# Two transformer blocks with attention, pooling and feed-forward branches

A Trainium2 kernel in raw Bass, and a series of changes to it. Each change is traced through the code, then its result is given.

Each operation is a `Step` in a `Stream`, which belongs to one engine and owns one semaphore. A step lists the steps it comes after, and `emit` turns each that no earlier wait on the engine covers into `wait_ge` on its stream's semaphore. Each `Ring` hands out buffer slots together with the steps recorded as their last users, so that the next writer of a slot waits for them. `run_jobs` splits each weight matrix into high and low halves in `Wh` and `Wl`, forms a three-term product in one of the `DB` banks and passes it to an evacuation function. Value projections are first copied to the single buffer `vt`; their transposes in `v_evac` are deferred through the list `later`, and `vt_free[0]` holds the last step that read `vt`.

## The inputs

The reference program's inputs, by name, type and shape:

~~~text
x: float32 [1, 1024, 1024]
w_in: float32 [1, 1024, 2304]
pool_w: float32 [1, 4, 128, 128]
pool_scale: float32 [1, 512]
attn_sinks: float32 [1, 8]
w_out: float32 [1, 1024, 1024]
norm_pre: float32 [1, 1024]
norm_post: float32 [1, 1024]
norm1_2: float32 [1, 1024]
w_in_2: float32 [1, 1024, 5128]
forget_bias_2: float32 [1, 8]
rel_bias_2: float32 [1, 8, 257]
w_branch_a_2: float32 [1, 512, 1024]
w_branch_b_2: float32 [1, 512, 1024]
w_out_2: float32 [1, 1024, 1024]
norm2_2: float32 [1, 1024]
w_up_2: float32 [1, 1024, 4096]
w_down_2: float32 [1, 4096, 1024]
final_norm_2: float32 [1024]
~~~

## The kernel

This version passes the check below. Parts that the changes do not touch are left out, as marked.

~~~python
import concourse.bass as bass
from concourse import mybir
from contextlib import ExitStack
F32 = mybir.dt.float32
F32R = mybir.dt.float32r
ALU = mybir.AluOpType
ACT = mybir.ActivationFunctionType
EPS = 1e-6
NEG = -1e30
BIG = 3.0e38
H = 512
TAG = [None]
class Step:
    __slots__ = ("stream", "value", "cost", "emit", "after", "begin", "done", "tag", "urgency")
    def __init__(self, stream, value, cost, emit, after):
        self.stream, self.value, self.cost, self.emit, self.after = stream, value, cost, emit, after
        self.begin = self.done = None
        self.tag = TAG[0]
        self.urgency = stream.urgency
class Stream:
    def __init__(self, plan, engine, name, urgency, unit=1, slack=0):
        self.engine, self.name, self.urgency, self.unit = engine, name, urgency, unit
        self.slack = slack
        self.steps = []
        self.sem = plan.scope.enter_context(plan.nc.semaphore(name))
        plan.streams.append(self)
    def __call__(self, cost, emit, *after):
        flat = []
        for a in after:
            if a is None:
                continue
            if isinstance(a, (list, tuple)):
                flat.extend(x for x in a if x is not None)
            else:
                flat.append(a)
        s = Step(self, self.unit * (len(self.steps) + 1), cost, emit, flat)
        self.steps.append(s)
        return s
class Plan:
    def __init__(self, nc, scope):
        self.nc, self.scope = nc, scope
        self.streams = []
# ... lines 43 to 85 left out
    def emit(self, engine, queue):
        seen = {}
        for st in queue:
            for d in st.after:
                if seen.get(d.stream.name, 0) < d.value:
                    engine.wait_ge(d.stream.sem, d.value)
                    seen[d.stream.name] = d.value
            st.emit(engine).then_inc(st.stream.sem, st.stream.unit)
def delay(source, sink):
    return 260 if sink == "tensor" else 200 if source == "tensor" or source == sink else 140
class Ring:
    def __init__(self, n):
        self.n, self.next, self.users = n, 0, [[] for _ in range(n)]
    def take(self):
        i = self.next % self.n
        self.next += 1
        old, self.users[i] = self.users[i], []
        return i, old
    def free(self, i, *steps):
        self.users[i] = [s for s in steps if s is not None]
def dve(n):
    return 75 + 1.04 * n
def dve2(n):
    return 70 + 0.52 * n
def act(n):
    return 95 + 0.83 * n
def act_exp(n):
    return 280 + 0.83 * n
def pool(n):
    return 240 + 0.85 * n
def two_block_kernel(nc, xt, w1, wo1, w2, wfa, wba, wbb, wo2, wup, wdn, poolw, vec, alibi, relb,
                     consts, out):
    G_PRE, G_POST, G_N1, G_N2, G_FIN, PSC, SINK, FB, RELC = 0, 8, 16, 24, 32, 40, 44, 52, 60
    x1d = nc.dram_tensor("x1_scratch", (2, 128, 8, H), F32, kind="Internal").ap()
    oad = nc.dram_tensor("oa_scratch", (4, 128, 1024), F32, kind="Internal").ap()
    obd = nc.dram_tensor("ob_scratch", (4, 128, 1024), F32, kind="Internal").ap()
    gd = nc.dram_tensor("gate_scratch", (16, 128, 1024), F32, kind="Internal").ap()
    cd = nc.dram_tensor("c_scratch", (64, 128), F32, kind="Internal").ap()
    with ExitStack() as scope:
        P = Plan(nc, scope)
        def sb(stack, name, shape, dt=F32):
            return stack.enter_context(nc.sbuf_tensor(name, shape, dt))
# ... lines 128 to 177 left out
        T = named
        xa, C, y, xb, xe = T["xa"], T["C"], T["y"], T["xb"], T["xe"]
        acc, sq, hb = T["acc"], T["sq"], T["hb"]
        def ps(name):
            return scope.enter_context(nc.psum_tensor(name, [128, H], F32))
        S = [ps("S%d" % i) for i in range(2)]
        TB = [ps("T%d" % i) for i in range(2)]
        PV = ps("PV")
        DB = [ps("D%d" % i) for i in range(3)]
# ... lines 187 to 198 left out
        a_o = Stream(P, "scalar", "act_o", 0)
        a_ev = Stream(P, "scalar", "act_evac", 3)
        a_w = Stream(P, "scalar", "act_weights", 5)
        v_norm = Stream(P, "vector", "dve_norm", 0)
        v_nlo = Stream(P, "vector", "dve_norm_lo", 0)
        v_res = Stream(P, "vector", "dve_residual", 0)
        v_sq = Stream(P, "vector", "dve_squares", 0)
        v_max = Stream(P, "vector", "dve_max", 2)
        v_nrm = Stream(P, "vector", "dve_normalise", 2)
        v_pt = Stream(P, "vector", "dve_pt", 1)
        v_o = Stream(P, "vector", "dve_o", 0)
        v_ev = Stream(P, "vector", "dve_evac", 3)
        v_w = Stream(P, "vector", "dve_weights", 5)
        g_b = Stream(P, "gpsimd", "pool_bias", 1)
        g_n = Stream(P, "gpsimd", "pool_norm", 0)
        g_w = Stream(P, "gpsimd", "pool_weights", 2)
        d_w = [Stream(P, "sync", "dma_w%d" % i, 2, 16) for i in range(3)]
        d_x = [Stream(P, "sync", "dma_x%d" % i, 1, 16) for i in range(8)]
        d_s = [Stream(P, "sync", "dma_spill%d" % i, 0, 16) for i in range(4)]
        d_k = [[[Stream(P, "sync", "dma_k%d%d%d" % (s, half, h), 0, 16) for h in range(2)] for half in range(2)]
               for s in range(2)]
        d_nb = [Stream(P, "sync", "dma_nb%d" % i, 1, 16) for i in range(2)]
        def dma(stream, dst, src, kb, *after):
            return stream(kb * 1024 / 200.0, lambda e: e.dma_start(dst, src), *after)
        def once(name, dst, src, kb, *after):
            return dma(Stream(P, "sync", name, 1, 16), dst, src, kb, *after)
        raw_ring, w_ring = Ring(3), Ring(2)
        on_pool = [False]
        def split(src, dst_hi, dst_lo, waits, *loads_after):
            r, old = raw_ring.take()
            ld = dma(d_w[r], Wr[:, r, :], src, 512, old, *loads_after)
            hi = a_w(act(1024), lambda e: e.copy(dst_hi, Wr[:, r, :]), ld, waits)
            sub = g_w if on_pool[0] else v_w
            lo = sub(2400 if on_pool[0] else dve(1024), lambda e: e.tensor_tensor(
                dst_lo, Wr[:, r, :], dst_hi.bitcast(F32), ALU.subtract), hi, waits)
            raw_ring.free(r, hi, lo)
            return hi, lo
        def weights(src):
            w, old = w_ring.take()
            hi, lo = split(src, Wh[:, w, :], Wl[:, w, :], old)
            return w, hi, lo
        def mm_group(out_ap, terms, waits, cost):
            n = len(terms)
            last = None
            for i in range(0, n, 4):
                part = terms[i:i + 4]
                def emit(e, part=part, i=i):
                    for j, (st, mv, _) in enumerate(part):
                        m = e.matmul(out_ap, st, mv, start=(i + j == 0), stop=(i + j == n - 1))
                    return m
                need = [s for t in part for s in t[2]]
                last = pe(cost * len(part), emit, waits if i == 0 else None, need)
            return last
        def product(wslot, hi, lo, kcount, koff, mh, ml, ready, waits):
            d, old = d_ring.take()
            wh = lambda k: Wh[:, wslot, (koff + k) * 128:(koff + k + 1) * 128]
            wl = lambda k: Wl[:, wslot, (koff + k) * 128:(koff + k + 1) * 128]
            ks = k_order if kcount == 8 else range(kcount)
            terms = [(wh(k), mh(k), ready(k)[0:1] + [hi]) for k in ks]
            terms += [(wh(k), ml(k), ready(k)) for k in ks]
            terms += [(wl(k), mh(k), [lo]) for k in ks]
            return d, mm_group(DB[d][:, :], terms, old, 216)
        k_order = list(range(8))
        h_ready = [[None] * 8 for _ in range(2)]
        h_users = [None, None]
        def proj(job, half):
            w, hi, lo = job
            d, t = product(w, hi, lo, 8, 0, lambda k: Hh[:, half, k, :], lambda k: Hl[:, half, k, :],
                           lambda k: list(h_ready[half][k]), None)
            h_users[half] = t
            return d, t
        later = []
        def flush():
            while later:
                later.pop(0)[1]()
        def run_jobs(order, evac):
            for src, key, halves in order:
                TAG[0] = key
                job = weights(src)
                for half in halves:
                    d, t = proj(job, half)
                    w_ring.free(job[0], t)
                    for x in later:
                        x[0] -= 1
                    while later and later[0][0] <= 0:
                        later.pop(0)[1]()
                    f = evac(key, half, d, t)
                    if f:
                        later.append(list(f))
        def split_to(hi_ap, lo_ap, src, n, waits, after):
            hi = a_norm(act(n), lambda e: e.copy(hi_ap, src), after, waits)
            lo = v_nlo(dve(n), lambda e: e.tensor_tensor(lo_ap, src, hi_ap.bitcast(F32), ALU.subtract),
                       hi, after)
            return hi, lo
        c_ld = once("dma_cst", cst[:, :], consts[:, 0:256], 128)
        loaded = once("dma_vec", vc[:, :], vec, 34)
        nsink = v_norm(dve(8), lambda e: e.tensor_scalar(sm[:, 0:8], vc[:, SINK:SINK + 8], -1.0, None, ALU.mult), loaded)
        hsc = v_norm(dve(4), lambda e: e.tensor_scalar(sm[:, 8:12], vc[:, PSC:PSC + 4], 0.5, None, ALU.mult), loaded)
        mhalf = g_n(300, lambda e: e.memset(sm[:, 12:16], -0.5))
        ms_t = sb(scope, "ms_t", [128, 8])
        rs_t = sb(scope, "rs_t", [128, 8])
        def squares(half, c, src, ready):
            view = src[:, half, 2 * c:2 * c + 2, :].rearrange("p k t -> p (k t)")
            if c == 0:
                s = a_sq(act(1024), lambda e: e.activation(acc[:, :], view, ACT.Square), ready, norm_free)
                norm_free[:] = [s]
            else:
                s = a_sq(act(1024), lambda e: e.activation(sq[:, :], view, ACT.Square), ready, norm_free)
                s = v_sq(dve(1024), lambda e: e.tensor_tensor(acc[:, :], acc[:, :], sq[:, :], ALU.add), s)
                norm_free[:] = [s]
        norm_free = []
        def rstd(half):
            _, old = pv_ring.take()
            ms, rs = ms_t[:, half * 4:half * 4 + 4], rs_t[:, half * 4:half * 4 + 4]
            def sums(e):
                for b in range(4):
                    for c in range(2):
                        m = e.matmul(PV[:, b:b + 1], acc[:, c * H + b * 128:c * H + (b + 1) * 128],
                                     ones[:, 0:1], start=(c == 0), stop=(c == 1))
                return m
            a = pe_norm(8 * 430, sums, norm_free, old, c_ld)
# ... lines 320 to 328 left out
        hb_ring = Ring(2)
        def to_h(half, k, src, gcol, rs, waits=None):
            i, old = hb_ring.take()
            a = v_norm(dve(H), lambda e: e.scalar_tensor_tensor(
                hb[:, i, :], src[:, half, k, :], vc[:, gcol + k:gcol + k + 1], PV[:, :], ALU.mult, ALU.mult),
                rs, old, norm_in, loaded)
            hi = a_norm(act(H), lambda e: e.copy(Hh[:, half, k, :], hb[:, i, :]), a, waits)
            lo = v_nlo(dve(H), lambda e: e.tensor_tensor(Hl[:, half, k, :], hb[:, i, :],
                                                          Hh[:, half, k, :].bitcast(F32), ALU.subtract), hi, waits)
            hb_ring.free(i, hi, lo)
            h_ready[half][k] = [hi, lo]
            return a, lo
# ... lines 341 to 354 left out
        def cols(half):
            return slice(half * H, half * H + H)
        def q_evac(QQ, half, d, t, waits):
            cs, bank = cols(half), DB[d]
            h0 = a_ev(act(H), lambda e: e.activation(QQ(0)[0:64, cs], bank[0:64, :], ACT.Copy, scale=0.125), t, waits)
            h1 = a_ev(act(H), lambda e: e.activation(QQ(1)[64:128, cs], bank[64:128, :], ACT.Copy, scale=0.125), t)
            l0 = v_ev(dve(H), lambda e: e.scalar_tensor_tensor(
                QQ(0)[64:128, cs], bank[0:64, :], 0.125, QQ(0)[0:64, cs].bitcast(F32), ALU.mult, ALU.subtract), h1)
            l1 = v_ev(dve(H), lambda e: e.scalar_tensor_tensor(
                QQ(1)[0:64, cs], bank[64:128, :], 0.125, QQ(1)[64:128, cs].bitcast(F32), ALU.mult, ALU.subtract), h1)
            d_ring.free(d, l1)
            return [h1, l1]
        def k_evac(K, kset, half, d, t, waits):
            cs, bank = cols(half), DB[d]
            r = [slice(0, 64), slice(64, 128)]
            for h in range(2):
                hi = a_ev(act(H), lambda e, h=h: e.copy(K[r[h], h, 0, cs], bank[r[h], :]), t, waits)
            ends = [hi]
            for h in range(2):
# ... lines 374 to 376 left out
                ends.append(dma(d_k[kset][half][h], K[r[1 - h], h, :, cs].bitcast(F32), K[r[h], h, :, cs].bitcast(F32),
                                256, lo, waits))
            d_ring.free(d, lo)
            return ends
        vt_free = [None]
        def v_copy(d, t):
            a = a_ev(act(H), lambda e: e.copy(vt[:, :], DB[d][:, :]), t, vt_free[0])
            d_ring.free(d, a)
            return a
        def v_evac(V, half, ready, waits):
            d, old = d_ring.take()
            def tr(e):
                for b in range(4):
                    m = e.transpose(DB[d][:, b * 128:b * 128 + 128], vt[:, b * 128:b * 128 + 128], ident)
                return m
            t = pe(4 * 109, tr, ready, old)
            vt_free[0] = t
            src = DB[d][:, :].rearrange("p (b h c) -> p b h c", b=4, h=2)
            dst = V[:, :, half * 4:half * 4 + 4, :].rearrange("p h b c -> p b h c")
            hi = a_ev(act(H), lambda e: e.copy(dst[:, :, :, 0:64], src), t, waits)
            lo = v_ev(dve(H), lambda e: e.tensor_tensor(dst[:, :, :, 64:128], src,
                                                        dst[:, :, :, 0:64].bitcast(F32), ALU.subtract), hi, waits)
            d_ring.free(d, lo)
            return [hi, lo]
# ... lines 401 to 407 left out
        def sm_row(i):
            return 32 + 16 * i
# ... lines 410 to 418 left out
            def qk(e):
                for hh in range(2):
                    o = S[si][:, hh * 256 + lo_col:hh * 256 + 256]
                    q = QQs[:, qt % 3, hh, b * 128:b * 128 + 128]
                    ks = slice(b * 128 + 128 - n, b * 128 + 128)
                    e.matmul(o, q, Ks[:, g, 0, ks], start=True, stop=False)
                    m = e.matmul(o, q, Ks[:, g, 1, ks], start=False, stop=True)
                return m
# ... lines 427 to 446 left out
        def swa_back(row):
# ... lines 448 to 452 left out
            lo_col = kbs[0] * 256
            def tr(e):
                for kb in kbs:
                    for hh in range(2):
                        m = e.transpose(TB[ti][:, kb * 256 + hh * 128:kb * 256 + hh * 128 + 128],
                                        SPs[:, pi, hh, kb * 128:kb * 128 + 128], ident)
                return m
# ... lines 460 to 468 left out
            def pv(e):
                todo = [(kb, p) for kb in kbs for p in (ph, pl)]
                for i, (kb, p) in enumerate(todo):
                    m = e.matmul(PV[:, 0:256], Vs[:, g, b - 1 + kb, :], p[:, kb * 256:kb * 256 + 256],
                                 start=(i == 0), stop=(i == len(todo) - 1))
                return m
# ... lines 475 to 481 left out
            ot_free[0] = o
            pv_ring.free(0, o)
            o_done[qt, half] = o
            if b == 7:
                st1["end", qt] = [p, o]
        def attention1(qt):
            for b in range(8):
                swa_back(swa_front(qt, b))
        tg_ring = Ring(2)
        def silu2(d, t):
            i, old = tg_ring.take()
            a = a_ev(act(H), lambda e: e.activation(tg[:, i, :], DB[d][:, :], ACT.Tanh, scale=0.5), t, old)
            s = v_ev(dve(H), lambda e: e.scalar_tensor_tensor(tg[:, i, :], tg[:, i, :], 1.0, DB[d][:, :],
                                                              ALU.add, ALU.mult), a)
            d_ring.free(d, s)
            return i, s
        c_done = {}
        ub, t1, t2, pb, pwt, rcp = (T[n] for n in ("ub", "t1", "t2", "pb", "pwt", "rcp"))
        pool_old = {}
        pb_free = [None, None]
        def ev1(key, half, d, t):
            kind, i = key
            if kind == "k":
                st1["k"][half] = k_evac(Ks, 0, half, d, t, None)
            elif kind == "q":
                old = st1["end", i - 3] if i >= 3 else None
                st1["q"][i, half] = q_evac(lambda h: QQs[:, i % 3, h, :], half, d, t, old)
            elif kind == "v":
                c = v_copy(d, t)
                def later():
                    st1["v"][half] = v_evac(Vs, half, c, None)
                return 1, later
            elif kind == "ag":
                s, st = silu2(d, t)
                ct = C[:, half, 4 + i, :]
                f = v_ev(dve(H), lambda e: e.scalar_tensor_tensor(ct, ct, 0.5, tg[:, s, :], ALU.mult, ALU.mult),
                         st, o_done[i, half])
                tg_ring.free(s, f)
                c_done[half, 4 + i] = f
            elif kind == "u":
                g, w = i, 2 << i
                u = ub[:, g % 2, :]
                if half == 0:
                    z = v_ev(80, lambda e: e.memset(u[:, 0:16], 0.0), attn1_end, pool_old.get((g - 2, 1)))
                else:
                    z = None
                cp = a_ev(act(H), lambda e: e.copy(u[:, 16 + half * H:16 + half * H + H], DB[d][:, :]), t,
                          attn1_end, pool_old.get((g - 2, 1)))
                d_ring.free(d, cp)
                uu = u[:, half * H:half * H + 528]
                bufs = [t1[:, half, :], t2[:, half, :]]
                src, off, last = uu, 0, [cp, z, pool_old.get((g - 1, half))]
                for lv in range(g + 1):
                    dst, sh = bufs[lv % 2], 1 << lv
                    off2 = off + sh
                    last = v_ev(dve(528 - off2), lambda e, dst=dst, src=src, off2=off2, off=off, sh=sh:
                                e.tensor_tensor(dst[:, off2:528], src[:, off2:528], src[:, off:528 - sh], ALU.add), last)
                    src, off = dst, off2
                pt = pb[:, half, :]
                waits = [last, pb_free[half], attn1_end[-1]]
                if half == 0:
                    m = v_ev(90, lambda e: e.tensor_tensor(pt[:, 0:16], src[:, 16:32], rcp[:, g, :], ALU.mult), waits, rc_ld)
                    v_ev(90, lambda e: e.tensor_tensor(pt[:, 0:16], pt[:, 0:16], uu[:, 16:32], ALU.subtract), m)
                    f = v_ev(dve(496), lambda e: e.scalar_tensor_tensor(
                        pt[:, 16:H], src[:, 32:528], 1.0 / w, uu[:, 32:528], ALU.mult, ALU.subtract), last)
                else:
                    f = v_ev(dve(H), lambda e: e.scalar_tensor_tensor(
                        pt, src[:, 16:528], 1.0 / w, uu[:, 16:528], ALU.mult, ALU.subtract), waits)
                pool_old[g, half] = f
                pooled[g, half] = f
            elif kind == "pg":
                g = i
                s, st = silu2(d, t)
                def later():
                    pool_mix(g, half, s, st)
                return 2, later
        def pool_mix(g, half, s, st):
                m, old = d_ring.take()
                mx = pe(858, lambda e: e.matmul(DB[m][:, :], pwt[:, g * 128:g * 128 + 128], pb[:, half, :],
                                                start=True, stop=True), pooled[g, half], old, pw)
                pb_free[half] = mx
                f = v_ev(dve(H), lambda e: e.scalar_tensor_tensor(
                    C[:, half, g, :], DB[m][:, :], sm[:, 8 + g:9 + g], tg[:, s, :], ALU.mult, ALU.mult),
                    mx, st, hsc, norm1_end)
                d_ring.free(m, f)
                tg_ring.free(s, f)
                c_done[half, g] = f
        pooled = {}
        attn1_end = []
        J = lambda lst: [(w1[n], key, halves) for n, key, halves in lst]
        both = [0, 1]
        first = [(12, ("k", 0), [0]), (8, ("q", 0), [0]), (13, ("v", 0), [0]), (9, ("q", 1), [0]),
                 (12, ("k", 0), [1]), (8, ("q", 0), [1]), (13, ("v", 0), [1]), (9, ("q", 1), [1])]
        run_jobs(J(first), ev1)
        flush()
        attention1(0)
        attention1(1)
        run_jobs(J([(10, ("q", 2), both)]), ev1)
        attention1(2)
        run_jobs(J([(11, ("q", 3), both)]), ev1)
        attention1(3)
        run_jobs(J([(14 + i, ("ag", i), both) for i in range(3)]), ev1)
        attn1_end[:] = st1["end", 3] + st1["end", 2]
        pw = once("dma_poolw", pwt[:, :], poolw, 256, attn1_end)
# ... lines 586 to 598 left out
        for half in range(2):
            old = h_users[half]
            for k in k_order:
                h_ready[half][k] = list(split_to(Hh[:, half, k, :], Hl[:, half, k, :], C[:, half, k, :], H,
                                                 old, c_done[half, k]))
        y_ready = {}
        def ev2(n, half, d, t):
            cp = a_ev(act(H), lambda e: e.copy(y[:, half, n, :], DB[d][:, :]), t, h_ready[half][n], h_ready[half][7])
            d_ring.free(d, cp)
            y_ready[half, n] = cp
            if n % 2 == 1:
                squares(half, n // 2, y, [cp] + attn1_end)
        def residual_and_norm(half):
            rs = rstd(half)
            xs = []
            for k in range(8):
                yk, xk = y[:, half, k, :], xb[:, half, k, :]
                a = v_norm(dve(H), lambda e, k=k, yk=yk: e.scalar_tensor_tensor(
                    yk, yk, vc[:, G_POST + k:G_POST + k + 1], PV[:, :], ALU.mult, ALU.mult), rs, y_ready[half, k])
                b = v_res(dve(H), lambda e, yk=yk, xk=xk: e.tensor_tensor(xk, xk, yk, ALU.add), a, xb_ld[half, k // 2])
                xs.append(b)
            pv_ring.free(0, a)
            sp = dma(d_s[half], x1d[half], xb[:, half, :, :], 2048, xs[-1])
            for c in range(4):
                squares(half, c, xb, xs[2 * c + 1])
            rs = rstd(half)
            for k in range(8):
                a, lo = to_h(half, k, xb, G_N1, rs, h_users[half])
            pv_ring.free(0, a)
            return sp, [b, a, lo, h_ready[half][7][0]], xs[-1]
        for half in range(2):
            on_pool[0] = half == 1
            run_jobs([(wo1[n], n, [half]) for n in range(8)], ev2)
            if half == 0:
                x1_spill0, _, y0_end = residual_and_norm(0)
        x1_spill1, norm2_end, y_end = residual_and_norm(1)
        k_order[:] = range(8)
        x_end = norm2_end + [x1_spill0, x1_spill1]
        nb, osb, fat, SP, PTb = T["nb"], T["os"], T["fat"], T["SP"], T["PTb"]
        fT = tg[0:16, :, :].rearrange("p a b -> p (a b)")
        cq, LL, triu = T["cq"], T["LL"], T["triu"]
        tri_ld = once("dma_triu", triu[:, :], consts[:, 320:448], 64, norm2_end)
        f_parts = {}
        def forget_weights():
            r, rold = raw_ring.take()
            w, wold = w_ring.take()
            ld = dma(d_w[r], Wr[:, r, 0:64], wfa, 32, rold)
            src = Wr[:, r, 0:64].rearrange("p (k c) -> p k c", k=8)
            dst = Wh[:, w, 0:128].rearrange("p (k c) -> p k c", k=8)
            hi = a_w(act(64), lambda e: e.copy(dst[:, :, 0:8], src), ld, wold)
            lo = v_w(dve(64), lambda e: e.tensor_tensor(dst[:, :, 8:16], src, dst[:, :, 0:8].bitcast(F32),
                                                        ALU.subtract), hi)
            raw_ring.free(r, hi, lo)
            return w, dst, lo
        def forget_proj(job, half):
            w, Wf, ready = job
            d, old = d_ring.take()
            terms = [(Wf[:, k, :], Hh[:, half, k, :], h_ready[half][k][0:1] + [ready]) for k in range(8)]
            terms += [(Wf[:, k, :], Hl[:, half, k, :], h_ready[half][k]) for k in range(8)]
            t = mm_group(DB[d][0:16, :], terms, old, 216)
            w_ring.free(w, t)
            h_users[half] = t
            c = a_ev(act(H), lambda e: e.copy(fT[:, half * H:half * H + H], DB[d][0:16, :]), t)
            d_ring.free(d, c)
            f_parts[half] = c
        def forget_cumulate():
            _, old = pv_ring.take()
            def tr(e):
                for b in range(8):
                    m = e.transpose(PV[:, b * 16:b * 16 + 16], fT[:, b * 128:b * 128 + 128], cst[0:16, 0:16])
                return m
            t = pe_norm(8 * 109, tr, f_parts[0], f_parts[1], old)
            tg_ring.free(0, t)
            tg_ring.free(1, t)
            ft = fat[:, :, 0:16]
            z, m_, a_ = fat[:, :, 16:24], fat[:, :, 0:8], fat[:, :, 8:16]
            cp = a_sq(act(128), lambda e: e.copy(ft, PV[:, 0:128].rearrange("p (b c) -> p b c", b=8)), t, norm2_end)
            v = v_res(80, lambda e: e.tensor_tensor(z, fat[:, :, 0:8], fat[:, :, 8:16], ALU.add), cp)
            v = v_res(80, lambda e: e.tensor_tensor(z, z, vc[:, FB:FB + 8].unsqueeze(1).broadcast_to([128, 8, 8]),
                                                   ALU.add), v)
            v = v_res(80, lambda e: e.tensor_scalar(m_, z, 0.0, None, ALU.min), v)
            v = v_res(80, lambda e: e.scalar_tensor_tensor(a_, z, 0.0, m_, ALU.max, ALU.subtract), v)
            a = a_sq(300, lambda e: e.activation(a_, a_, ACT.Exp, scale=-1.0), v)
            v = v_res(80, lambda e: e.tensor_scalar(a_, a_, 1.0, None, ALU.add), a)
            a = a_sq(1600, lambda e: e.activation(a_, a_, ACT.Ln), v)
            v = v_res(80, lambda e: e.tensor_tensor(LL[:, :, :], m_.rearrange("p b h -> p h b"),
                                                   a_.rearrange("p b h -> p h b"), ALU.subtract), a)
            L2 = LL[:, :, :].rearrange("p h b -> p (h b)")
            def cum(e):
                e.matmul(PV[:, 0:64], triu[:, :], L2, start=True, stop=True)
                return e.matmul(PV[:, 64:128], ones, L2, start=True, stop=True)
            t = pe_norm(900, cum, v, cp, tri_ld)
            a = a_sq(act(64), lambda e: e.copy(LL[:, :, :], PV[:, 64:128].rearrange("p (h b) -> p h b", h=8)), t)
            for b in range(1, 7):
                v = v_res(80, lambda e, b=b: e.tensor_tensor(LL[:, :, b], LL[:, :, b - 1], LL[:, :, b], ALU.add), a if b == 1 else v)
            c0 = v_res(100, lambda e: e.tensor_copy(cq[:, :, 0:1], PV[:, 0:64].rearrange("p (h b) -> p h b", h=8)[:, :, 0:1]), v)
            c1 = v_res(100, lambda e: e.tensor_tensor(cq[:, :, 1:8], PV[:, 0:64].rearrange("p (h b) -> p h b", h=8)[:, :, 1:8],
                                                     LL[:, :, 0:7], ALU.add), v)
            t = pe_norm(109, lambda e: e.transpose(PV[0:64, 128:256], cq[:, :, :].rearrange("p h b -> p (h b)"), ident), c1)
            a = a_sq(act(128), lambda e: e.activation(triu[0:64, :], PV[0:64, 128:256], ACT.Copy, scale=-1.0), t)
            pv_ring.free(0, a)
            s = dma(d_s[2], cd, triu[0:64, :], 32, a)
            return c1, s
        slot = []
        for par in range(2):
            slot.append({"QQ": T["QQ%d" % par], "K": T["K%d" % par], "V": T["V%d" % par]})
        st2 = {}
        spr2, ptr2, os_ring = Ring(4), Ring(3), Ring(2)
        nb_free = [x_end, x_end]
        cstate = {}
        pair_end = {}
        o_spill = {}
        def head_bias(hd):
            s = hd % 2
            if hd < 8:
                ld = dma(d_nb[s], nb[:, s, :],
                         bass.AP(cd.tensor, hd * 1024, [[0, 128], [1, 1024]]), 512, nb_free[s], cstate["spill"])
                return [ld]
            h = hd - 8
            ld = dma(d_nb[s], nb[:, s, 384:640], relb[h], 128, nb_free[s])
            a = g_b(pool(384), lambda e: e.tensor_copy(nb[:, s, 0:384], vc[:, RELC + h:RELC + h + 1].broadcast_to([128, 384])),
                    nb_free[s], g_b.steps[-1])
            b = g_b(150, lambda e: e.memset(nb[64:128, s, 0:64], NEG), a)
            c = g_b(150, lambda e: e.memset(nb[0:64, s, 576:640], NEG), ld, b)
            return [ld, a, b, c]
        def row_front(hd, qb, bias):
            par, hh = (hd // 2) % 2, hd % 2
            sl = slot[par]
            fox = hd < 8
            k0 = 0 if fox else max(0, qb - 4)
            nk = (qb + 1 - k0) * 128
            pi, pold = spr2.take()
            base = 32 + 8 * pi
            buf = SP[:, pi, 0:nk]
# ... lines 733 to 756 left out
                def qk(e, si=si, a0=a0, a1=a1):
                    q = sl["QQ"][:, hh, qb * 128:qb * 128 + 128]
                    o = S[si][:, 0:a1 - a0]
                    e.matmul(o, q, sl["K"][:, hh, 0, k0 * 128 + a0:k0 * 128 + a1], start=True, stop=False)
                    return e.matmul(o, q, sl["K"][:, hh, 1, k0 * 128 + a0:k0 * 128 + a1], start=False, stop=True)
# ... lines 762 to 775 left out
        def pair_back(hd, j, rows):
# ... lines 777 to 796 left out
            for gi, grp in enumerate(groups):
# ... lines 798 to 800 left out
                for kb, qs in grp:
                    lay.append((kb, qs, off))
                    off += 128 * len(qs)
                def tr(e, lay=lay, ti=ti):
                    for kb, qs, o in lay:
                        for i, q in enumerate(qs):
                            r = rows[q]
                            c0 = (kb - r["k0"]) * 128
                            m = e.transpose(TB[ti][:, o + i * 128:o + i * 128 + 128],
                                            SP[:, r["pi"], c0:c0 + 128], ident)
                    return m
# ... lines 812 to 817 left out
                def pv(e, lay=lay, ph=ph, pl=pl, done=done):
                    i = done
                    for kb, qs, o in lay:
                        for p in (ph, pl):
                            m = e.matmul(PV[:, qs[0] * 128:qs[-1] * 128 + 128], sl["V"][:, hh, kb, :],
                                         p[:, o:o + 128 * len(qs)], start=(i == 0), stop=(i == n_mm - 1))
                            i += 1
                    return m
# ... lines 826 to 833 left out
            o = v_o(dve(256), lambda e: e.tensor_tensor(osb[0:64, oi, :], PV[0:64, 0:256], osb[0:64, oi, :], ALU.add), c)
            pv_ring.free(0, o)
            h = hd % 8
            dst = oad if hd < 8 else obd
            w = dma(d_o[oi], dst[h // 2, hh * 64:hh * 64 + 64, j * 256:j * 256 + 256], osb[0:64, oi, :], 64, o)
            os_ring.free(oi, w)
            o_spill.setdefault((hd // 8, h // 2), {})[oi] = w
            pair_end[hd // 2] = [pp, t]
        d_o = [Stream(P, "sync", "dma_o%d" % i, 0, 16) for i in range(2)]
        def attention2(pair):
            TAG[0] = ("att", pair)
            for hd in (2 * pair, 2 * pair + 1):
                bias = head_bias(hd)
                for j in range(4):
                    pair_back(hd, j, [row_front(hd, 2 * j, bias), row_front(hd, 2 * j + 1, bias)])
        def ev3(key, half, d, t):
            kind, pr = key
            sl = slot[pr % 2]
            if pr == 0:
                old = pool_end
            elif pr == 1:
                old = y_end if kind == "k" else y0_end
            else:
                old = pair_end[pr - 2]
            if kind == "q":
                st2["q", pr, half] = q_evac(lambda h: sl["QQ"][:, h, :], half, d, t, old)
            elif kind == "k":
                st2["k", pr, half] = k_evac(sl["K"], pr % 2, half, d, t, old)
            else:
                c = v_copy(d, t)
                def later():
                    st2["v", pr, half] = v_evac(sl["V"], half, c, old)
                return 1, later
        def w2jobs(pr, halves, kinds="qkv"):
            base = 0 if pr < 4 else 12
            return [(w2[base + {"q": 0, "k": 4, "v": 8}[kd] + pr % 4], (kd, pr), halves) for kd in kinds]
        run_jobs(w2jobs(0, [0]) + w2jobs(1, [0], "qvk"), ev3)
        on_pool[0] = False
        run_jobs(w2jobs(0, [1]), ev3)
        fjob = forget_weights()
        forget_proj(fjob, 0)
        forget_proj(fjob, 1)
        cstate["cq"], cstate["spill"] = forget_cumulate()
        run_jobs(w2jobs(1, [1]), ev3)
        gate_end = {}
        ma_r, ma_x, gb_r, gb_x = (T[n] for n in ("ma_r", "ma_x", "gb_r", "gb_x"))
        ma = lambda n, cs: ma_x[:, n, cs] if n < 1 else ma_r[:, n - 1, cs]
        gbv = lambda n, cs: gb_r[:, n, cs] if n < 1 else gb_x[:, n - 1, cs]
        def gate_place(i):
            return ma if i < 8 else gbv
        def gates(ids, waits=None):
            def ev(i, half, d, t):
                if waits is None:
                    s, old = tg_ring.take()
                    dst = tg[:, s, :]
                else:
                    dst, old = gate_place(i)(i % 8, cols(half)), waits
                a = a_ev(act(H), lambda e: e.activation(dst, DB[d][:, :], ACT.Tanh, scale=0.5), t, old)
                d_ring.free(d, a)
                if waits is None:
                    w = dma(d_g[s], gd[i, :, cols(half)], dst, 256, a)
                    tg_ring.free(s, w)
                    gate_end[i, half] = w
                    gate_spill[s] = w
# ... lines 898 to 914 left out
        o_ready = {}
        def load_o(which, src, waits):
            for i in range(4):
                o_ready[which, i] = split(src[i], oh[:, i, :], ol[:, i, :], waits, list(o_spill[which, i].values()))
        def branch(job, n2, half, which):
            w, hi, lo = job
            cs = cols(half)
            return product(w, hi, lo, 4, n2 * 4, lambda k: oh[:, k, cs], lambda k: ol[:, k, cs],
                           lambda k: list(o_ready[which, k]), None)
# ... lines 924 to 972 left out
        def ev4(n, half, d, t):
            xk = xe[:, half, n, :]
            f = v_ev(dve(H), lambda e: e.tensor_tensor(xk, DB[d][:, :], xk, ALU.add), t, x2_ld[half, n // 2])
            d_ring.free(d, f)
            if n % 2 == 1:
                squares(half, n // 2, xe, [f] + branch_end)
        def norm_h(half, gcol):
            rs = rstd(half)
            for k in range(8):
                a, lo = to_h(half, k, xe, gcol, rs, h_users[half])
            pv_ring.free(0, a)
# ... lines 984 to 992 left out
        def ev_up(f, half, d, t):
            i, old = r_ring.take()
            r = tg[:, i, :]
            a = a_ev(act(H), lambda e: e.activation(r, DB[d][:, :], ACT.Relu), t, old, branch_end)
            v = v_ev(dve(H), lambda e: e.scalar_tensor_tensor(r, DB[d][:, :], 0.0, r, ALU.max, ALU.mult), a)
            d_ring.free(d, v)
            hi = a_ev(act(H), lambda e: e.copy(Fh[:, half, f, :], r), v, f_users[half])
            lo = v_ev(dve(H), lambda e: e.tensor_tensor(Fl[:, half, f, :], r, Fh[:, half, f, :].bitcast(F32), ALU.subtract),
                      hi, f_users[half])
            r_ring.free(i, hi, lo)
            f_ready[half][f] = [hi, lo]
# ... lines 1004 to 1047 left out
            def _(e):
                P.emit(e, queues["tensor"])
            @block.vector
            def _(e):
                P.emit(e, queues["vector"])
            @block.scalar
            def _(e):
                P.emit(e, queues["scalar"])
            @block.gpsimd
            def _(e):
                P.emit(e, queues["gpsimd"])
            @block.sync
            def _(e):
                P.emit(e, queues["sync"])
                for s in final:
                    e.wait_ge(s.stream.sem, s.value)
debug = None
def kernel(**inputs):
    import numpy as np
    import concourse.bacc as bacc
    from concourse.bass_utils import run_bass_kernel_spmd
    arrays = layouts({k: np.asarray(v) for k, v in inputs.items()})
    nc = bacc.Bacc("TRN2", target_bir_lowering=False, num_devices=1)
    aps = [nc.dram_tensor(n, a.shape, F32, kind="ExternalInput").ap() for n, a in arrays.items()]
    out = nc.dram_tensor("out", (2, 128, 8, H), F32, kind="ExternalOutput").ap()
    two_block_kernel(nc, *aps, out)
    r = run_bass_kernel_spmd(nc, [arrays], core_ids=[0])
    o = r.results[0]["out"]
    return np.ascontiguousarray(o.transpose(0, 3, 2, 1).reshape(1, 1024, 1024))
def layouts(i):
    import numpy as np
    def jobs(w, k=8):
        n = w.shape[1] // 128
        return w.reshape(k, 128, n, 128).transpose(2, 1, 0, 3).reshape(n, 128, k * 128)
    def branch(w):
        return w.reshape(4, 128, 4, 2, 128).transpose(2, 1, 3, 0, 4).reshape(4, 128, 1024)
    def columns(v):
        return v.reshape(8, 128).T
    def rows(v):
        return np.broadcast_to(v[None, :], (128, v.shape[0]))
# ... lines 1088 to 1120 left out
~~~

## The check

Each version is built for the chip and then run in the instruction-level simulator with its race detector on. The run must end, and the outputs must be finite and agree with the reference within bounds. A version can fail by a data race (a PSUM bank conflict among them), a semaphore race, a deadlock, NaN or inf, wrong values, a read of memory that it has not written, or a refusal by the build. The simulator fills memory that was never written with NaN and refuses most reads of bytes that still belong to an earlier tile.

## Change 1, to the kernel above

~~~diff
--- before.py
+++ after.py
@@ -228,9 +228,8 @@
             r, old = raw_ring.take()
             ld = dma(d_w[r], Wr[:, r, :], src, 512, old, *loads_after)
             hi = a_w(act(1024), lambda e: e.copy(dst_hi, Wr[:, r, :]), ld, waits)
-            sub = g_w if on_pool[0] else v_w
-            lo = sub(2400 if on_pool[0] else dve(1024), lambda e: e.tensor_tensor(
-                dst_lo, Wr[:, r, :], dst_hi.bitcast(F32), ALU.subtract), hi, waits)
+            lo = v_w(dve(1024), lambda e: e.tensor_tensor(dst_lo, Wr[:, r, :], dst_hi.bitcast(F32),
+                                                          ALU.subtract), hi, waits)
             raw_ring.free(r, hi, lo)
             return hi, lo
         def weights(src):
~~~

The low-half subtraction in `split` now always runs on the vector engine in stream `v_w`, where it used to go to gpsimd in `g_w` whenever `on_pool[0]` was set. Two things are to be checked: whether every reuse of `Wr` and every read of `dst_lo` waits on the `v_w` step now returned as `lo`, and whether nothing in the plan still needs a step in `g_w`.

In the printed code `on_pool[0]` was set over 14 jobs: eight of `wo1` and six of the first `w2jobs` run. For these `lo` is now a `Step` of `v_w`. `raw_ring.free(r, hi, lo)` records it; the ring has three slots, so the third take afterwards returns it in `old`, and `ld` waits on it before refilling `Wr[:, r, :]`.

For `dst_lo`, the `wl` terms of `product` carry `[lo]`, and `load_o` keeps both steps in `o_ready`. `emit` waits on `d.stream.sem` at `d.value`, whichever engine owns the stream. The Trainium skill's page "PSUM — Partial Sum Buffer" calls the VectorE queue strict FIFO, so a count of N means that the N-th `v_w` step is done. The write itself still takes `waits`. Every reuse and read is covered.

As for `g_w`, its only printed caller was `sub`. `forget_weights` names `v_w`, `mhalf` is in `g_n`, and `head_bias` indexes `g_b.steps[-1]`. Each printed wait names a step, listed in `after` or in `final`, so an empty `g_w` is never waited on.

Verdict: it passes the check.

Result: the version passed the check.

## Change 2, to the kernel above

This one passes the check and is taken as given; later changes start from it.

~~~diff
--- before.py
+++ after.py
@@ -668,8 +668,6 @@
                     m = e.transpose(PV[:, b * 16:b * 16 + 16], fT[:, b * 128:b * 128 + 128], cst[0:16, 0:16])
                 return m
             t = pe_norm(8 * 109, tr, f_parts[0], f_parts[1], old)
-            tg_ring.free(0, t)
-            tg_ring.free(1, t)
             ft = fat[:, :, 0:16]
             z, m_, a_ = fat[:, :, 16:24], fat[:, :, 0:8], fat[:, :, 8:16]
             cp = a_sq(act(128), lambda e: e.copy(ft, PV[:, 0:128].rearrange("p (b c) -> p b c", b=8)), t, norm2_end)
~~~

## Change 3, on top of change 2

~~~diff
--- before.py
+++ after.py
@@ -267,24 +267,27 @@
                            lambda k: list(h_ready[half][k]), None)
             h_users[half] = t
             return d, t
-        later = []
+        later, waited = [], []
         def flush():
             while later:
-                later.pop(0)[1]()
-        def run_jobs(order, evac):
+                waited.pop(0)
+                later.pop(0)()
+        def run_jobs(order, evac, lag=2):
             for src, key, halves in order:
                 TAG[0] = key
                 job = weights(src)
                 for half in halves:
                     d, t = proj(job, half)
                     w_ring.free(job[0], t)
-                    for x in later:
-                        x[0] -= 1
-                    while later and later[0][0] <= 0:
-                        later.pop(0)[1]()
+                    for i in range(len(later)):
+                        waited[i] += 1
+                    while later and waited[0] >= lag:
+                        waited.pop(0)
+                        later.pop(0)()
                     f = evac(key, half, d, t)
                     if f:
-                        later.append(list(f))
+                        later.append(f)
+                        waited.append(0)
         def split_to(hi_ap, lo_ap, src, n, waits, after):
             hi = a_norm(act(n), lambda e: e.copy(hi_ap, src), after, waits)
             lo = v_nlo(dve(n), lambda e: e.tensor_tensor(lo_ap, src, hi_ap.bitcast(F32), ALU.subtract),
@@ -510,7 +513,7 @@
                 c = v_copy(d, t)
                 def later():
                     st1["v"][half] = v_evac(Vs, half, c, None)
-                return 1, later
+                return later
             elif kind == "ag":
                 s, st = silu2(d, t)
                 ct = C[:, half, 4 + i, :]
@@ -554,7 +557,7 @@
                 s, st = silu2(d, t)
                 def later():
                     pool_mix(g, half, s, st)
-                return 2, later
+                return later
         def pool_mix(g, half, s, st):
                 m, old = d_ring.take()
                 mx = pe(858, lambda e: e.matmul(DB[m][:, :], pwt[:, g * 128:g * 128 + 128], pb[:, half, :],
@@ -693,9 +696,10 @@
             c1 = v_res(100, lambda e: e.tensor_tensor(cq[:, :, 1:8], PV[:, 0:64].rearrange("p (h b) -> p h b", h=8)[:, :, 1:8],
                                                      LL[:, :, 0:7], ALU.add), v)
             t = pe_norm(109, lambda e: e.transpose(PV[0:64, 128:256], cq[:, :, :].rearrange("p h b -> p (h b)"), ident), c1)
-            a = a_sq(act(128), lambda e: e.activation(triu[0:64, :], PV[0:64, 128:256], ACT.Copy, scale=-1.0), t)
+            a = a_sq(act(128), lambda e: e.activation(vt[0:64, 0:128], PV[0:64, 128:256], ACT.Copy, scale=-1.0), t, vt_free[0])
             pv_ring.free(0, a)
-            s = dma(d_s[2], cd, triu[0:64, :], 32, a)
+            s = dma(d_s[2], cd, vt[0:64, 0:128], 32, a)
+            vt_free[0] = s
             return c1, s
         slot = []
         for par in range(2):
@@ -861,7 +865,7 @@
                 c = v_copy(d, t)
                 def later():
                     st2["v", pr, half] = v_evac(sl["V"], half, c, old)
-                return 1, later
+                return later
         def w2jobs(pr, halves, kinds="qkv"):
             base = 0 if pr < 4 else 12
             return [(w2[base + {"q": 0, "k": 4, "v": 8}[kd] + pr % 4], (kd, pr), halves) for kd in kinds]
~~~

Deferred evacuations now all wait `lag=2` products, counted in `waited`, unless `flush` runs them sooner, and `forget_cumulate` stages its spill to `cd` in `vt` instead of `triu`. Two things are to be checked: whether each `v_evac` sets `vt_free[0]` before the next `v_copy` reads it, and whether no `v_copy` result in `vt` still awaits its deferred transposes when `forget_cumulate` writes `vt[0:64, 0:128]`.

In `first`, the half-0 `("v", 0)` is followed by `("q", 1)` and the half-1 `("k", 0)`. There `waited[0]` reaches 2, so `v_evac` sets `vt_free[0]` before the half-1 `v_copy`. In the pair jobs, v of pair 0 is followed by q and v of pair 1, and the pop precedes that `evac`. The printed lists keep this order.

`run_jobs(w2jobs(0, [1]), ev3)` ends with kind v: `v_copy` fills `vt`, and its `later` joins with count 0. `forget_proj` calls `mm_group`, not `run_jobs`, so the count stays 0 through `forget_cumulate`. There `vt_free[0]` still names the transposes of pair 1, half 0. The staging copy waits on its own `t` and on those, then writes `vt[0:64, 0:128]`. The pending `v_evac` is planned two products later; its transposes wait on `c` and their bank's `old`. No edge joins them to the staging write, so the two race on `vt`.

That `v_evac` also replaces `s` in `vt_free[0]`, leaving the next `v_copy` unordered against the DMA. `s` waits on `a`, so the staging conflict comes first.

Verdict: it fails with a data race.

Result: the version failed with a data race.

~~~text
RaceCondition: Single-core race (core 0)
WRITE(vt) without proper synchronization with prior op READ(vt) which is PE instruction #2006, but this WRITE is only synchronized with PE instructions through #2005.
Prior Instruction I-2492 :  PE Matmult out=[dt.float32@D2_set:[[512, 128], [1, 128]]] in=[dt.float32@cst_set:[[256, 128], [1, 128]], dt.float32@vt_set:[[512, 128], [1, 128]]] start_tensor_calc=True stop_tensor_calc=True is_transpose=True tile_size=(128, 128) tile_position=(0, 0) 
Current Instruction I-15753 : ACT Activation wait:S[pe_norm]>=15 out=[dt.float32@vt_set:[[512, 64], [1, 128]]] in=[dt.float32@PV_set+128:[[512, 64], [1, 128]], 0, -1, 0] func=ActivationFunctionType.Copy  update:S[act_squares]++1
~~~

## Change 4, on top of change 2

~~~diff
--- before.py
+++ after.py
@@ -662,40 +662,41 @@
             d_ring.free(d, c)
             f_parts[half] = c
         def forget_cumulate():
-            _, old = pv_ring.take()
+            d, old = d_ring.take()
             def tr(e):
                 for b in range(8):
-                    m = e.transpose(PV[:, b * 16:b * 16 + 16], fT[:, b * 128:b * 128 + 128], cst[0:16, 0:16])
+                    m = e.transpose(DB[d][:, b * 16:b * 16 + 16], fT[:, b * 128:b * 128 + 128], cst[0:16, 0:16])
                 return m
-            t = pe_norm(8 * 109, tr, f_parts[0], f_parts[1], old)
+            t = pe(8 * 109, tr, f_parts[0], f_parts[1], old)
             ft = fat[:, :, 0:16]
             z, m_, a_ = fat[:, :, 16:24], fat[:, :, 0:8], fat[:, :, 8:16]
-            cp = a_sq(act(128), lambda e: e.copy(ft, PV[:, 0:128].rearrange("p (b c) -> p b c", b=8)), t, norm2_end)
-            v = v_res(80, lambda e: e.tensor_tensor(z, fat[:, :, 0:8], fat[:, :, 8:16], ALU.add), cp)
-            v = v_res(80, lambda e: e.tensor_tensor(z, z, vc[:, FB:FB + 8].unsqueeze(1).broadcast_to([128, 8, 8]),
+            cp = a_ev(act(128), lambda e: e.copy(ft, DB[d][:, 0:128].rearrange("p (b c) -> p b c", b=8)), t, norm2_end)
+            v = v_ev(80, lambda e: e.tensor_tensor(z, fat[:, :, 0:8], fat[:, :, 8:16], ALU.add), cp)
+            v = v_ev(80, lambda e: e.tensor_tensor(z, z, vc[:, FB:FB + 8].unsqueeze(1).broadcast_to([128, 8, 8]),
                                                    ALU.add), v)
-            v = v_res(80, lambda e: e.tensor_scalar(m_, z, 0.0, None, ALU.min), v)
-            v = v_res(80, lambda e: e.scalar_tensor_tensor(a_, z, 0.0, m_, ALU.max, ALU.subtract), v)
-            a = a_sq(300, lambda e: e.activation(a_, a_, ACT.Exp, scale=-1.0), v)
-            v = v_res(80, lambda e: e.tensor_scalar(a_, a_, 1.0, None, ALU.add), a)
-            a = a_sq(1600, lambda e: e.activation(a_, a_, ACT.Ln), v)
-            v = v_res(80, lambda e: e.tensor_tensor(LL[:, :, :], m_.rearrange("p b h -> p h b"),
+            v = v_ev(80, lambda e: e.tensor_scalar(m_, z, 0.0, None, ALU.min), v)
+            v = v_ev(80, lambda e: e.scalar_tensor_tensor(a_, z, 0.0, m_, ALU.max, ALU.subtract), v)
+            a = a_ev(300, lambda e: e.activation(a_, a_, ACT.Exp, scale=-1.0), v)
+            v = v_ev(80, lambda e: e.tensor_scalar(a_, a_, 1.0, None, ALU.add), a)
+            a = a_ev(1600, lambda e: e.activation(a_, a_, ACT.Ln), v)
+            v = v_ev(80, lambda e: e.tensor_tensor(LL[:, :, :], m_.rearrange("p b h -> p h b"),
                                                    a_.rearrange("p b h -> p h b"), ALU.subtract), a)
             L2 = LL[:, :, :].rearrange("p h b -> p (h b)")
             def cum(e):
-                e.matmul(PV[:, 0:64], triu[:, :], L2, start=True, stop=True)
-                return e.matmul(PV[:, 64:128], ones, L2, start=True, stop=True)
-            t = pe_norm(900, cum, v, cp, tri_ld)
-            a = a_sq(act(64), lambda e: e.copy(LL[:, :, :], PV[:, 64:128].rearrange("p (h b) -> p h b", h=8)), t)
+                e.matmul(DB[d][:, 0:64], triu[:, :], L2, start=True, stop=True)
+                return e.matmul(DB[d][:, 64:128], ones, L2, start=True, stop=True)
+            t = pe(900, cum, v, cp, tri_ld)
+            a = a_ev(act(64), lambda e: e.copy(LL[:, :, :], DB[d][:, 64:128].rearrange("p (h b) -> p h b", h=8)), t)
             for b in range(1, 7):
-                v = v_res(80, lambda e, b=b: e.tensor_tensor(LL[:, :, b], LL[:, :, b - 1], LL[:, :, b], ALU.add), a if b == 1 else v)
-            c0 = v_res(100, lambda e: e.tensor_copy(cq[:, :, 0:1], PV[:, 0:64].rearrange("p (h b) -> p h b", h=8)[:, :, 0:1]), v)
-            c1 = v_res(100, lambda e: e.tensor_tensor(cq[:, :, 1:8], PV[:, 0:64].rearrange("p (h b) -> p h b", h=8)[:, :, 1:8],
+                v = v_ev(80, lambda e, b=b: e.tensor_tensor(LL[:, :, b], LL[:, :, b - 1], LL[:, :, b], ALU.add), a if b == 1 else v)
+            c0 = v_ev(100, lambda e: e.tensor_copy(cq[:, :, 0:1], DB[d][:, 0:64].rearrange("p (h b) -> p h b", h=8)[:, :, 0:1]), v)
+            c1 = v_ev(100, lambda e: e.tensor_tensor(cq[:, :, 1:8], DB[d][:, 0:64].rearrange("p (h b) -> p h b", h=8)[:, :, 1:8],
                                                      LL[:, :, 0:7], ALU.add), v)
-            t = pe_norm(109, lambda e: e.transpose(PV[0:64, 128:256], cq[:, :, :].rearrange("p h b -> p (h b)"), ident), c1)
-            a = a_sq(act(128), lambda e: e.activation(triu[0:64, :], PV[0:64, 128:256], ACT.Copy, scale=-1.0), t)
-            pv_ring.free(0, a)
-            s = dma(d_s[2], cd, triu[0:64, :], 32, a)
+            t = pe(109, lambda e: e.transpose(DB[d][0:64, 128:256], cq[:, :, :].rearrange("p h b -> p (h b)"), ident), c1)
+            a = a_ev(act(128), lambda e: e.activation(vt[0:64, 0:128], DB[d][0:64, 128:256], ACT.Copy, scale=-1.0), t, vt_free[0])
+            d_ring.free(d, a)
+            s = dma(d_s[2], cd, vt[0:64, 0:128], 32, a)
+            vt_free[0] = s
             return c1, s
         slot = []
         for par in range(2):
~~~

`forget_cumulate` moves from `PV` to a `DB` bank taken from `d_ring`, uses the `pe`, `a_ev` and `v_ev` streams, and stages its spill in `vt` instead of `triu`. Two things are to be checked: whether `DB[d]` passes to its next user only after every read of it here, and whether `vt` holds no data still awaiting a deferred `v_evac` when the staging copy writes it.

`d_ring.free(d, a)` records only the last `a`. Before it, `cum` waits on `cp`; the first `LL` addition waits on the copy of `DB[d][:, 64:128]`; `c0` precedes `c1` in `v_ev`; the last transpose waits on `c1`; and `a` waits on that transpose. All other reads of the bank precede `a`, so the bank passes on safely.

For `vt`, `run_jobs(w2jobs(0, [1]), ev3)` ends with kind v. Its `v_copy` fills `vt` and its `later` joins with count 1, which only another product in `run_jobs` lowers. `forget_proj` is not one, so the transposes are still unplanned in `forget_cumulate`, and `vt_free[0]` names those of pair 1, half 0. The staging copy passes that wait and writes `vt[0:64, 0:128]`. At the q product of pair 1, half 1, `v_evac` plans transposes that wait on `c`, the older copy, and on `old` of another bank. None waits on the staging `a`, so they read `vt` unsynchronised with its write.

`v_evac` also replaces `s` in `vt_free[0]`, so the next `v_copy` can overtake the DMA; `s` itself waits on `a`, so that conflict is later.

Verdict: it fails with a data race.

Result: the version failed with a data race.

~~~text
RaceCondition: Single-core race (core 0)
READ(vt) without proper synchronization with prior op WRITE(vt) which is Activation instruction #370, but this READ is only synchronized with Activation instructions through #369.
Prior Instruction I-15741 : ACT Activation wait:S[pe_dense]>=389 out=[dt.float32@vt_set:[[512, 64], [1, 128]]] in=[dt.float32@D0_set+128:[[512, 64], [1, 128]], 0, -1, 0] func=ActivationFunctionType.Copy  update:S[act_evac]++1
Current Instruction I-2462 :  PE Matmult out=[dt.float32@D2_set:[[512, 128], [1, 128]]] in=[dt.float32@cst_set:[[256, 128], [1, 128]], dt.float32@vt_set:[[512, 128], [1, 128]]] start_tensor_calc=True stop_tensor_calc=True is_transpose=True tile_size=(128, 128) tile_position=(0, 0) 
~~~
